# A change to a kernel

A Trainium2 kernel in Tile. Each change is traced through the code before it is run; then its result is given, and at the end why.

## The inputs

From the reference program:

~~~python
D_MODEL = 1024
BATCH = 1
SEQ = 256
DEPTH = 1
PLE_DIM = 256
EPS = 1e-6
SSD_HEADS = 16
SSD_HEAD_DIM = 64
SSD_INNER = SSD_HEADS * SSD_HEAD_DIM
SSD_GROUPS = 2
SSD_STATE = 64
SSD_CONV = 4
SSD_CHUNK = 128
SSD_CONV_CH = SSD_INNER + 2 * SSD_GROUPS * SSD_STATE
ATT_HEADS = 16
ATT_HEAD_DIM = 64
ATT_INNER = ATT_HEADS * ATT_HEAD_DIM
MOBA_BLOCK = 256
MOBA_TOPK = 3
MOBA_QCHUNK = 16
ROPE_THETA = 10000.0
IN_SPLITS = (SSD_INNER, SSD_CONV_CH, SSD_HEADS, ATT_INNER, ATT_INNER, ATT_INNER, D_MODEL, D_MODEL)
IN_WIDTH = 7440
N_GROUPS = 4
EXPERTS_PER_GROUP = 8
TOPK_IN_GROUP = 2
D_EXPERT = 256
kernel_name = "hybrid_ssd_moba_hiermoe_block"
~~~

The reference program's inputs, by name, type and shape:

~~~text
x: float32 [1, 256, 1024]
p: float32 [1, 1, 256, 256]
positions: int32 [1, 256]
attn_norm_w: float32 [1, 1024]
w_in: float32 [1, 1024, 7440]
conv_w: float32 [1, 4, 1280]
conv_b: float32 [1, 1280]
dt_bias: float32 [1, 16]
a_log: float32 [1, 16]
d_skip: float32 [1, 16]
ssd_norm_w: float32 [1, 1024]
w_ssd_out: float32 [1, 1024, 1024]
w_attn_out: float32 [1, 1024, 1024]
w_out: float32 [1, 1024, 1024]
moe_norm_w: float32 [1, 1024]
w_router_group: float32 [1, 1024, 4]
b_router_group: float32 [1, 4]
w_router_expert: float32 [1, 1024, 32]
b_router_expert: float32 [1, 32]
w_exp_gate: float32 [1, 4, 8, 1024, 256]
w_exp_up: float32 [1, 4, 8, 1024, 256]
w_exp_down: float32 [1, 4, 8, 256, 1024]
ple_norm_w: float32 [1, 1024]
w_ple: float32 [1, 256, 1024]
w_ple_gate: float32 [1, 1024, 1024]
final_norm_w: float32 [1024]
~~~

## The kernel

This version passes the check below. Parts that the changes do not touch are left out, as marked.

~~~python
from collections import deque
import numpy as np
import concourse.bass as bass
import concourse.tile as tile
from concourse import mybir
from concourse.bass import ds
F32 = mybir.dt.float32
F32R = mybir.dt.float32r
BF16 = mybir.dt.bfloat16
I32 = mybir.dt.int32
U32 = mybir.dt.uint32
AF = mybir.ActivationFunctionType
OP = mybir.AluOpType
AX = mybir.AxisListType
ET = mybir.EngineType
PSUM = bass.MemoryType.PSUM
DRAM = bass.MemoryType.DRAM
P = 128
D = 1024
S = 256
NT = S // P
NK = D // P
NE = 32
CAP = 32
PREFETCH = {100: 4, 108: 1, 130: 4, 140: 2, 150: 2, 158: 1, 168: 1, 170: 1, 171: 5}
SPLIT_AHEAD = 2
SPLIT_UNTIL = 32
LOAD_AHEAD = 4
LOAD_UNTIL = 26
NPRE = 25
FIRST = 1
SCORES_FIRST = 200
NT1 = ((6, 0), (7, 0))
OUT_ACT = 384
EARLY_SPLITS = 5
SPLIT_FIRST = 260
PLE_AT = 72
EMBED_AT = 6
MAXOV = 16
EPS = 1e-6
NPAGE = 26
NQUART = 4
BIG = -1.0e30
MAGIC = 12582912.0
IN_CHUNKS = (
    [("t0", 2304, 464), ("bc", 2048, 256), ("x0", 1024, 512), ("x1", 1536, 512)]
    + [(f"t{i}", 2304 + 464 + 448 * (i - 1), 448) for i in range(1, 6)]
    + [("t6", 5008, 384)]
    + [("z0", 0, 512), ("z1", 512, 512)]
    + [("gs0", 5392, 512), ("gs1", 5904, 512), ("ga0", 6416, 512), ("ga1", 6928, 512)]
)
def columns(widths):
    at, o = {}, 0
    for n, w in widths:
        at[n] = (o, w)
        o += w
    return at, o
CST, CSTW = columns((("slot1", 32), ("io32", 32), ("gid", 32), ("io16", 16), ("eid", 1), ("r32", 8)))
PAR, PARW = columns((("mnw", 8), ("pnw", 8), ("br", 36)))
EARLY, EARLYW = columns((("triu", 128), ("zero", 128), ("cmask", 128), ("ones", 128), ("invf", 32),
                         ("cw", 40), ("cb", 10), ("snw", 8), ("dskip", 8), ("alog", 16), ("dtb", 16)))
CSAW = EARLY["cw"][0]
def two_over_pi_parts():
# ... lines 64 to 68 left out
    for _ in range(6):
        q = Fraction(2) ** (e - 11)
        n = r // q
        parts.append(float(n * q))
        r -= n * q
        e -= 11
    return parts
def split_row_blocks(w, cols):
    out = []
    for c0, cw in cols:
        for h in range(2):
            out.append(w[h * 512:(h + 1) * 512, c0:c0 + cw].reshape(4, P, cw).transpose(1, 0, 2).reshape(-1))
    return np.concatenate(out)
def rows_apart(w):
    e, r, c = w.shape
    return np.ascontiguousarray(w.reshape(e, r // P, P, c).transpose(0, 2, 1, 3)).reshape(e, r, c)
def feature_cols(v):
    return v.reshape(-1, P).T
def halves_apart(w):
    e, r, c = w.shape
    return np.ascontiguousarray(w.reshape(e, 2, P, 2, c // 2).transpose(0, 2, 3, 1, 4)).reshape(e, 2 * r, c // 2)
# ... lines 90 to 94 left out
    def put(n, v):
        m, d = (CST, c) if n in CST else (EARLY, ca)
        d[:, m[n][0]:m[n][0] + m[n][1]] = v
# ... lines 98 to 146 left out
def build(tc, nc, A, out):
    from contextlib import ExitStack
    with ExitStack() as ctx:
        ctx.enter_context(tc.manual_schedule(engines={ET.SP}))
        emit(ctx, tc, nc, A, out)
def emit(ctx, tc, nc, A, out):
    V, SC, PE, G, SP = nc.vector, nc.scalar, nc.tensor, nc.gpsimd, nc.sync
    kp = ctx.enter_context(tc.tile_pool(name="keep", bufs=1))
    sm = ctx.enter_context(tc.tile_pool(name="small", bufs=2))
    pgp = ctx.enter_context(tc.tile_pool(name="pages", bufs=NPAGE))
    qp = ctx.enter_context(tc.tile_pool(name="quarter", bufs=NQUART))
    psp = ctx.enter_context(tc.tile_pool(name="psum", bufs=1, space=PSUM))
    drp = ctx.enter_context(tc.tile_pool(name="dram", bufs=1, space=DRAM))
    def pg(shape, name, dt=F32):
        return pgp.tile([P] + shape, dt, tag="pg", name=name)
    def qt(shape, name, dt=F32):
        return qp.tile([P] + shape, dt, tag="qt", name=name)
    def acc(name, n=2):
        return [psp.tile([P, 512], F32, tag="acc", name=f"{name}_{i}", bufs=4) for i in range(n)]
    def ps1(shape, name, parts=P, dt=F32):
        return psp.tile([parts] + shape, dt, tag="s", name=name, bufs=2)
    def ps2(shape, name, parts=P, dt=F32):
        return psp.tile([parts] + shape, dt, tag="pt", name=name, bufs=1)
    def ps3(shape, name, parts=P):
        return psp.tile([parts] + shape, F32, tag="o", name=name, bufs=1)
    mm = lambda o, l, r, start, stop: PE.matmul(o, l, r, start=start, stop=stop, skip_group_check=True)
    def mmh(o, l, r, start, stop):
        with tc.high_priority(offset=FIRST):
            mm(o, l, r, start, stop)
    def late(f):
        return lambda *a, **k: tc.keep_in_program_order(f(*a, **k))
    cst = kp.tile([P, CSTW], F32, name="cst")
    par = kp.tile([P, PARW], F32, name="par")
    C = lambda n: cst[:, CST[n][0]:CST[n][0] + CST[n][1]]
    R = lambda n: par[:, PAR[n][0]:PAR[n][0] + PAR[n][1]]
    x_sb = pg([NT, D], "x_sb")
    early = pg([2048], "early")
    E_ = lambda n: early[:, EARLY[n][0]:EARLY[n][0] + EARLY[n][1]]
    eo = [EARLYW]
    def et(shape, parts=P):
        n = int(np.prod(shape))
        a = early[0:parts, eo[0]:eo[0] + n]
        eo[0] += n
        assert eo[0] <= 2048
        if len(shape) == 1:
            return a
        names = "abcd"[:len(shape)]
        return a.rearrange(f"p ({' '.join(names)}) -> p {' '.join(names)}", **dict(zip(names, shape)))
    xn = pg([NT, D], "xn")
    ident = kp.tile([P, P], F32, name="ident")
    anb = pg([D], "anb")
    for c in range(2):
        SP.dma_start(x_sb[:, 0, 512 * c:512 * c + 512], A["x"][0:P, 512 * c:512 * c + 512])
    SP.dma_start(anb[0:1], A["anw"])
    SP.dma_start(ident, A["ident"])
    def spread(row, ones, name):
        for c, o in enumerate(acc(name)):
            mm(o, ones, row[0:1, 512 * c:512 * c + 512], True, True)
            SC.copy(row[:, 512 * c:512 * c + 512], o)
    blocks = []
    off = 0
    for n, c0, cw in IN_CHUNKS:
        for h in range(2):
            blocks.append((n, h, "w_in", off, cw))
            off += P * 4 * cw
    for src in ("w_so", "w_ao"):
        for c in range(2):
            for h in range(2):
                blocks.append((f"{src}{c}", h, src, (c * 2 + h) * P * 2048, 512))
    for h in range(2):
        for c in range(2):
            blocks.append((f"w_o{c}", h, "w_o", (c * 2 + h) * P * 2048, 512))
    raws, his, los = {}, {}, {}
    def w_load(b):
        n, h, src, off, cw = blocks[b]
        t = pg([4, cw], f"wr{b}")
        raws[b] = t
        tf = t.rearrange("p k c -> p (k c)")
        for o, n in ((0, 2 * cw), (2 * cw, 2 * cw)) if b == 0 else ((0, 4 * cw),):
            SP.dma_start(tf[:, o:o + n], bass.AP(tensor=A[src].tensor, offset=A[src].offset + off + o,
                                                 ap=[[4 * cw, P], [1, n]]))
    def split(hi, lo, raw, pieces, scales=None):
        n = raw.shape[1]
        if scales is not None:
            for i in range(n):
                sc = scales[:, i:i + 1]
                SC.activation(hi[:, i], raw[:, i], AF.Copy, scale=sc)
                V.scalar_tensor_tensor(lo[:, i], raw[:, i], sc, hi[:, i].bitcast(F32), op0=OP.mult, op1=OP.subtract)
            return
        st = n // pieces
        for i in range(pieces):
            split_rows(hi, lo, raw, slice(i * st, (i + 1) * st))
    def split_rows(hi, lo, raw, s):
        SC.copy(hi[:, s], raw[:, s])
        V.tensor_tensor(lo[:, s], raw[:, s], hi[:, s].bitcast(F32), op=OP.subtract)
    def w_split(b):
        cw = blocks[b][4]
        his[b], los[b] = pg([4, cw], f"wh{b}", F32R), pg([4, cw], f"wl{b}", F32R)
        with tc.high_priority(offset=SPLIT_FIRST if b > 2 else 1):
            split(his[b], los[b], raws.pop(b), 2)
    w_load(0)
    SP.dma_start(x_sb[:, 1, :], A["x"][P:2 * P, :])
    w_load(1)
    pos_i = kp.tile([P, NT], I32, name="pos_i")
    rank_c = kp.tile([P, 2 * P], BF16, name="rank_c")
    SP.dma_start(early[:, CSAW:EARLYW], A["par1"])
    SP.dma_start(early[:, 0:CSAW], A["csa"])
    SP.dma_start(pos_i, A["pos"])
    mhalf = kp.tile([P, 4], F32, name="mhalf")
    G.memset(xn[0:1, 1, 0:P], 1.0)
    G.memset(mhalf, -0.5)
    def rms_inv(ss, n, scale, eps, name, E=V):
        v = sm.tile([P, n], F32, name="v" + name, tag="rv")
        r = sm.tile([P, n], F32, name="r" + name, tag="rr")
        E.tensor_scalar(v, ss, scale, eps, op0=OP.mult, op1=OP.add)
        G.tensor_tensor(r, v, mhalf[:, 0:n], op=OP.pow)
        return r
    hT_hi, hT_lo = pg([NK, S], "hT_hi", F32R), pg([NK, S], "hT_lo", F32R)
    inv1 = {}
    def norm_factor(t):
        if t == 0:
            ss = sm.tile([P, 2], F32, name="ss0")
            SC.activation(xn[:, t, 0:512], x_sb[:, t, 0:512], AF.Square, accum_out=ss[:, 0:1])
            V.tensor_tensor_reduce(out=xn[:, t, 512:D], in0=x_sb[:, t, 512:D], in1=x_sb[:, t, 512:D], scale=1.0,
                                   scalar=0.0, op0=OP.mult, op1=OP.add, accum_out=ss[:, 1:2])
            tot = sm.tile([P, 1], F32, name="tot0")
            V.tensor_tensor(tot, ss[:, 0:1], ss[:, 1:2], op=OP.add)
        else:
# ... lines 275 to 277 left out
            tot = sm.tile([P, 1], F32, name="tot1")
            SC.activation(pg([D], "sq1"), x_sb[:, t, :], AF.Square, accum_out=tot)
        inv1[t] = rms_inv(tot, 1, 1.0 / D, EPS, f"a{t}")
    def norm_scale(t):
        for j in range(2):
            s = slice(512 * j, 512 * j + 512)
            if t:
                SC.activation(xn[:, t, s], xn[:, t, s], AF.Copy, scale=inv1[t])
            else:
                V.scalar_tensor_tensor(xn[:, t, s], x_sb[:, t, s], inv1[t], anb[:, s], op0=OP.mult, op1=OP.mult)
    def norm_transpose(t, j, between=lambda: None):
        ts_ = slice(t * P, (t + 1) * P)
        pt = ps1([4, P], f"hTp{t}{j}")
        for k4 in range(4):
            k = 4 * j + k4
            PE.transpose(pt[:, k4, :], xn[:, t, k * P:(k + 1) * P], ident)
        between()
        ks = slice(4 * j, 4 * j + 4)
        SC.copy(hT_hi[:, ks, ts_], pt)
        V.tensor_tensor(hT_lo[:, ks, ts_], pt, hT_hi[:, ks, ts_].bitcast(F32), op=OP.subtract)
    start = tc.manual_schedule(engines={ET.PE, ET.Activation, ET.DVE})
    start.__enter__()
    def row_splits(b):
        his[b], los[b] = (pg([4, blocks[b][4]], f"w{i}{b}", F32R) for i in "hl")
        rows = iter(range(4))
        def some_rows():
            i = next(rows)
            split_rows(his[b], los[b], raws[b], slice(i, i + 1))
            if i == 3:
                raws.pop(b)
        return some_rows
# ... lines 309 to 318 left out
    CW = lambda tap, f: cwh[:, tap * 10 + f:tap * 10 + f + 1]
    CB = lambda f: cwh[:, 40 + f:41 + f]
    trig = {}
    def emit_trig():
        W = NT * 32
# ... lines 324 to 329 left out
        posf = sm.tile([P, NT], F32, name="posf", tag="posf")
# ... lines 331 to 338 left out
        V.tensor_scalar(rd, pr, MAGIC, MAGIC, op0=OP.add, op1=OP.subtract)
        V.tensor_tensor(pr, pr, rd, op=OP.subtract)
# ... lines 341 to 343 left out
        V.tensor_scalar(r2, q, MAGIC, MAGIC, op0=OP.add, op1=OP.subtract)
        V.tensor_tensor(q, q, r2, op=OP.subtract)
# ... lines 346 to 353 left out
    T = {}
    def fm_chunk(b0, nf, rhs_hi, rhs_lo, name):
        ps = [t.rearrange("p (f s) -> p f s", f=2) for t in acc(name, nf // 2)]
        for h in range(2):
            ensure(b0 + h)
            hi, lo = his[b0 + h], los[b0 + h]
            for k4 in range(4):
                k = 4 * h + k4
                for f in range(nf):
                    fs = slice(f * P, (f + 1) * P)
                    st = k == 0 and f % 2 == 0
                    o = ps[f // 2][:, f % 2, :]
                    mmh(o, hi[:, k4, fs], rhs_hi[:, k, :], st, False)
                    mmh(o, hi[:, k4, fs], rhs_lo[:, k, :], False, False)
                    mmh(o, lo[:, k4, fs], rhs_hi[:, k, :], False, k == NK - 1)
                yield
            his.pop(b0 + h), los.pop(b0 + h)
        T[name] = ps
    def tm_chunk(b0, cw, name):
        ps = acc(name)
        order = [(h, t) for h in range(2) for t in range(NT)]
# ... lines 375 to 394 left out
        T[name] = ps
    loaded, splitted = [2], [2]
    def ensure(b, ahead=None):
        if ahead is None:
            ahead = SPLIT_AHEAD if b < SPLIT_UNTIL else 1
        while splitted[0] <= min(b + ahead, len(blocks) - 1):
            while loaded[0] <= min(splitted[0] + (LOAD_AHEAD if b < LOAD_UNTIL else 1), len(blocks) - 1):
                w_load(loaded[0])
                loaded[0] += 1
            w_split(splitted[0])
            splitted[0] += 1
    def conv_silu(ps, raw, u, f0, nf, name):
        for i in range(nf // 2):
            SC.copy(raw[:, 2 * i:2 * i + 2], ps[i])
        for f in range(nf):
            SC.activation(u[:, f, :], ps[f // 2][:, f % 2, :], AF.Identity, scale=CW(3, f0 + f), bias=CB(f0 + f))
        for f in range(nf):
            for d in (1, 2, 3):
                V.scalar_tensor_tensor(u[:, f, d:S], raw[:, f, 0:S - d], CW(3 - d, f0 + f), u[:, f, d:S],
                                       op0=OP.mult, op1=OP.add)
        SC.activation(raw, u, AF.Tanh)
        V.scalar_tensor_tensor(u, raw, 1.0, u, op0=OP.add, op1=OP.mult)
    def ev_bc():
        ssd_s = pg([4, 512], "ssd_s")
        T["ssd_s"] = ssd_s
        raw = ssd_s[:, 0].rearrange("p (f s) -> p f s", f=2)
        T["bc"] = ssd_s[:, 1].rearrange("p (f s) -> p f s", f=2)
        conv_silu(T.pop("ps_bc"), raw, T["bc"], 8, 2, "bc")
    def ev_x(c):
        if c == 0:
            T["xraw"] = pg([NK, S], "xraw")
            T["xs"] = pg([NK, S], "xsT")
        s = slice(4 * c, 4 * c + 4)
        conv_silu(T.pop(f"ps_x{c}"), T["xraw"][:, s], T["xs"][:, s], 4 * c, 4, f"x{c}")
        if c == 1:
            T.pop("xraw")
    def ev_t(i):
        ps = T.pop(f"ps_t{i}")
        cw = dict((n, w) for n, _, w in IN_CHUNKS)[f"t{i}"]
        a = 0
        if i == 0:
            for t in range(NT):
                V.tensor_tensor(T["dtv"][:, t], ps[t][:, 0:16], E_("dtb"), op=OP.add)
            a = 16
        g = 448 * i
        while a < cw:
            w = g // D
            if w not in T:
                T[w] = pg([NT, D], f"qkv{w}")
            n = min(cw - a, D - g % D)
            for t in range(NT):
                SC.copy(T[w][:, t, g % D:g % D + n], ps[t][:, a:a + n])
            a += n
            g += n
    def ev_z(c):
        ps = T.pop(f"ps_z{c}")
        if c == 0:
            T["gz"] = pg([NK, S], "gz")
        for i in range(2):
            g = T["gz"][:, 4 * c + 2 * i:4 * c + 2 * i + 2]
            SC.activation(g, ps[i], AF.Tanh, scale=0.5)
            V.scalar_tensor_tensor(g, g, 1.0, ps[i], op0=OP.add, op1=OP.mult)
    def ev_g(n, c):
        ps = T.pop(f"ps_{n}{c}")
        if c == 0:
            T["t" + n] = pg([NK, S], "t" + n)
        for i in range(2):
            SC.activation(T["t" + n][:, 4 * c + 2 * i:4 * c + 2 * i + 2], ps[i], AF.Tanh, scale=0.5)
    def dt_chain():
        n = NT * 16
        v = T["dtv"].rearrange("p a b -> p (a b)")
        t_ = lambda nm: et([n])
        ab, u, d, s, z, q = (t_("dt_" + c) for c in "audszq")
        V.scalar_tensor_tensor(ab, v, -1.0, v, op0=OP.mult, op1=OP.max)
        SC.activation(u, ab, AF.Exp, scale=-1.0)
        V.tensor_scalar(d, u, 2.0, None, op0=OP.add)
        V.reciprocal(d, d)
        V.tensor_tensor(s, u, d, op=OP.mult)
        V.tensor_tensor(z, s, s, op=OP.mult)
        V.tensor_scalar(q, z, 2.0 / 17, None, op0=OP.mult)
        for c in (15, 13, 11, 9, 7, 5, 3):
            V.scalar_tensor_tensor(q, q, 2.0 / c, z, op0=OP.add, op1=OP.mult)
        V.scalar_tensor_tensor(q, q, 2.0, s, op0=OP.add, op1=OP.mult)
        dt = et([NT, 16])
        V.scalar_tensor_tensor(dt.rearrange("p a b -> p (a b)"), v, 0.0, q, op0=OP.max, op1=OP.add)
        na = et([16])
        late(SC.activation)(na, E_("alog"), AF.Exp)
        dA = et([NT, 16])
        V.scalar_tensor_tensor(dA, dt, -1.0, na[:, None, :].to_broadcast([P, NT, 16]), op0=OP.mult, op1=OP.mult)
        T["dt"], T["dA"] = dt, dA
    def ssd():
# ... lines 486 to 503 left out
        scr = drp.tile([16, NT, P], F32, name="scr")
        SP.dma_start(scr, acT)
        LT = []
        for c in range(NT):
            t = pg([16, P], f"LT{c}")
            ap = bass.AP(tensor=scr.tensor, offset=scr.offset + c * P, ap=[[0, P], [S, 16], [1, P]])
            SP.dma_start(t, ap)
            LT.append(t)
        yield
        cb = T["ssd_s"][:, 2].rearrange("p (c g s) -> p c g s", c=NT, g=2)
        for g in range(2):
            pcb = ps1([NT, P], f"cb{g}")
            gs = slice(64 * g, 64 * g + 64)
            for c in range(NT):
                cs = slice(c * P, c * P + P)
                mm(pcb[:, c, :], bc[gs, 0, cs], bc[gs, 1, cs], True, True)
            SC.copy(cb[:, :, g, :], pcb)
        pb = ps2([P], "btok")
# ... lines 522 to 536 left out
        XC = pg([NT, D], "XC")
# ... lines 538 to 559 left out
        for _ in range(4):
# ... lines 561 to 581 left out
    def ssd_norm():
# ... lines 583 to 593 left out
        sc_ = sm.tile([P, 4], F32, name="ssqc", bufs=1)
        V.tensor_copy(sc_.rearrange("p (g t) -> p g t", g=2), pss[:, :, :, 0])
        inv = rms_inv(sc_, 4, 1.0 / 512, 4 * EPS, "ssd")
        for _ in range(3):
# ... lines 598 to 601 left out
        hi, lo = pg([NK, S], "yn_hi", F32R), pg([NK, S], "yn_lo", F32R)
# ... lines 603 to 636 left out
    def attention():
        qT, kT, v = T.pop("r0"), T.pop("r1"), T.pop(2)
        OT_hi, OT_lo = pg([NK, S], "OT_hi", F32R), pg([NK, S], "OT_lo", F32R)
        ex = {}
        def scores(f):
            s = [ps1([3 * P], f"sc{2 * f + hh}") for hh in range(2)]
            for a, n in ((0, P), (P, S)):
                for hh in (1, 0):
                    b = slice(64 * hh, 64 * hh + 64)
                    o = s[hh][:, a:a + n]
                    if (a, hh) == (0, 1):
                        mm(o, qT[b, f, a:a + P], kT[b, f, 0:n], True, True)
                    else:
                        with tc.high_priority(offset=SCORES_FIRST):
                            tc.keep_in_program_order(mm(o, qT[b, f, a:a + P], kT[b, f, 0:n], True, True))
            m, nm, su = (sm.tile([P, 4], F32, name=f"{n}{f}", tag=n, bufs=3) for n in ("m", "nm", "su"))
            for hh in range(2):
                e = ex[2 * f + hh] = qt([3 * P], f"e{2 * f + hh}")
                V.tensor_tensor_reduce(out=e[:, 0:P], in0=s[hh][:, 0:P], in1=cm0, scale=1.0, scalar=-3.0e38,
                                       op0=OP.add, op1=OP.max, accum_out=m[:, 2 * hh:2 * hh + 1])
                V.tensor_tensor_reduce(out=e[:, P:], in0=s[hh][:, P:], in1=cm1, scale=1.0, scalar=-3.0e38,
                                       op0=OP.add, op1=OP.max, accum_out=m[:, 2 * hh + 1:2 * hh + 2])
            V.tensor_scalar(nm, m, -0.125, None, op0=OP.mult)
            for hh in range(2):
                e = ex[2 * f + hh]
                for c, r in enumerate((slice(0, P), slice(P, 3 * P))):
                    i = 2 * hh + c
                    SC.activation(e[:, r], e[:, r], AF.Exp, scale=0.125, bias=nm[:, i:i + 1], accum_out=su[:, i:i + 1])
            V.reciprocal(su, su)
            for hh in range(2):
# ... lines 667 to 669 left out
        def trans(h):
            pt = ps2([3, P], f"eT{h}")
            for j in range(3):
                PE.transpose(pt[:, j, :], ex[h][:, j * P:(j + 1) * P], ident)
            (SC.copy if h % 2 else V.tensor_copy)(ex[h].rearrange("p (a b) -> p a b", a=3), pt)
        def pv(f):
            o = ps3([S], f"o{f}")
            for j in range(2):
                for hh in (1, 0):
                    h = 2 * f + hh
                    r = (0, S) if j == 0 else (S, 3 * P)
                    i = mm(o[64 * hh:64 * hh + 64, j * P:S], v[:, j, 64 * h:64 * h + 64], ex[h][:, r[0]:r[1]],
                           j == 0, j == 1)
                    if (j, hh) != (0, 1):
                        tc.keep_in_program_order(i)
            del ex[2 * f], ex[2 * f + 1]
            SC.copy(OT_hi[:, f, :], o)
            V.tensor_tensor(OT_lo[:, f, :], o, OT_hi[:, f, :].bitcast(F32), op=OP.subtract)
        for f in range(9):
            if f < 8:
                scores(f)
                yield
                yield
            if f:
                trans(2 * f - 2)
                yield
                trans(2 * f - 1)
                yield
                pv(f - 1)
                yield
        T["OT_hi"], T["OT_lo"] = OT_hi, OT_lo
    EW = {}
    PG_ORDER = [(0, 0), (0, 1), (1, 0), (1, 1)]
    pgraw, tail = [], {}
    nload = [0]
    def expert_load(e, w):
        if w[0] == "d":
            if w != "d1":
                EW["d", e] = pg([4, 512], f"wd{e}")
            r = slice(2 * int(w[1]), 2 * int(w[1]) + 2) if w[1:] else slice(0, 4)
            SP.dma_start(EW["d", e][:, r], A["w_d"][e].rearrange("(p r) d -> p r d", r=4)[:, r])
        else:
            if w[1:] != "1":
                EW[w[0], e] = pg([NK, 256], f"w{w[0]}{e}")
            r = slice(4 * int(w[1]), 4 * int(w[1]) + 4) if w[1:] else slice(0, NK)
            SP.dma_start(EW[w[0], e][:, r], A["w_" + w[0]][e].rearrange("(p k) f -> p k f", k=NK)[:, r])
    def ple_load():
        tail["wple"] = pg([2, D], "wple")
        SP.dma_start(tail["wple"], A["w_ple"].rearrange("(k p) d -> p k d", p=P))
    def rows_load():
        page = pg([D + 2 * NT * 256], "rows")
        tail["pin"] = page[:, 0:NT * 256].rearrange("p (t f) -> p t f", t=NT)
        SP.dma_start(tail["pin"], A["p"].rearrange("(t p) f -> p t f", p=P))
        tail["fnw"] = page[:, NT * 256:NT * 256 + D]
        SP.dma_start(tail["fnw"][0:1], A["fnw"])
        tail["pT"] = page[:, NT * 256 + D:].rearrange("p (k s) -> p k s", k=2)
        G.memset(tail["pT"][0:1, 0, 0:P], 1.0)
    def ple_gate_load(kh, c):
        raw = pg([4, 512], f"pgr{kh}{c}")
        SP.dma_start(raw.rearrange("p k c -> p (k c)"),
                     bass.AP(tensor=A["w_pg"].tensor, offset=A["w_pg"].offset + (2 * c + kh) * P * 2048,
                             ap=[[2048, P], [1, 2048]]))
        pgraw.append(raw)
    queue = deque((expert_load, 4 * q + j, w) for q in range(NE // 4) for w in "gud" for j in range(4))
    for _ in range(8):
        queue.pop()
    queue.extend((expert_load, NE - 4 + j, w) for w in ("u0", "u1", "d0", "d1") for j in range(4))
    queue.insert(PLE_AT, (ple_load,))
    queue.insert(PLE_AT, (rows_load,))
    queue.extend((ple_gate_load, kh, c) for kh, c in PG_ORDER)
    def prefetch(n):
        for _ in range(min(n, len(queue))):
            f, *a = queue.popleft()
            f(*a)
            nload[0] += 1
    sides = deque()
    def step(n=1):
        for _ in range(n):
            while sides:
                try:
                    next(sides[0])
                    break
                except StopIteration:
                    sides.popleft()
    step_no = [0]
    PRE = PREFETCH
    def tick():
        step()
        step_no[0] += 1
        prefetch(PRE.get(step_no[0], 0))
    def run(gen):
        for _ in gen:
            tick()
    b = 0
    T["dtv"] = kp.tile([P, NT, 16], F32, name="dtv")
    for n, c0, cw in IN_CHUNKS:
        if n[0] == "t":
            run(tm_chunk(b, cw, "ps_" + n))
            if n == "t0":
                xn = anb = None
                start.__exit__(None, None, None)
        else:
            run(fm_chunk(b, cw // P, hT_hi, hT_lo, "ps_" + n))
        b += 2
        if n == "bc":
            ev_bc()
        elif n[0] == "x":
            ev_x(int(n[1]))
            if n == "x1":
                sides.append(ssd())
        elif n[0] == "t":
            ev_t(int(n[1:]))
            if n == "t0":
                ensure(2, EARLY_SPLITS)
                for t, n in ((cst, "cst"), (par, "par"), (rank_c, "rank_c")):
                    SP.dma_start(t, A[n])
                late(V.tensor_scalar)(cwh, early[:, CSAW:CSAW + 50], 0.5, None, op0=OP.mult)
                dt_chain()
                emit_trig()
            if n == "t2":
                sides.append(rope(0))
            if n == "t4":
                sides.append(rope(1))
            if n == "t6":
                sides.append(attention())
        elif n[0] == "z":
            ev_z(int(n[1]))
            if n == "z1":
                sides.appendleft(ssd_norm())
        else:
            ev_g(n[:2], int(n[2]))
    hT_hi = hT_lo = None
    for c in range(2):
        run(fm_chunk(b, 4, T["yn_hi"], T["yn_lo"], f"ps_so{c}"))
        b += 2
        for i, ps in enumerate(T.pop(f"ps_so{c}")):
            o = T["tgs"][:, 4 * c + 2 * i:4 * c + 2 * i + 2]
            V.scalar_tensor_tensor(o, o, 1.0, ps, op0=OP.add, op1=OP.mult)
    T.pop("yn_hi"), T.pop("yn_lo")
    while sides:
        step()
    mT = []
    for c in range(2):
        mT.append(pg([2, 4, S], f"mT{c}", F32R))
        run(fm_chunk(b, 4, T["OT_hi"], T["OT_lo"], f"ps_ao{c}"))
        b += 2
        ta, ts_ = T["tga"], T["tgs"]
        for i, ps in enumerate(T.pop(f"ps_ao{c}")):
            s = slice(4 * c + 2 * i, 4 * c + 2 * i + 2)
            V.scalar_tensor_tensor(ta[:, s], ta[:, s], 1.0, ps, op0=OP.add, op1=OP.mult)
            V.tensor_tensor(ta[:, s], ta[:, s], ts_[:, s], op=OP.add)
            d = mT[c][:, :, 2 * i:2 * i + 2]
            SC.copy(d[:, 0], ta[:, s])
            V.tensor_tensor(d[:, 1], ta[:, s], d[:, 0].bitcast(F32), op=OP.subtract)
    for n in ("tga", "tgs", "OT_hi", "OT_lo"):
        T.pop(n)
    wrw = qt([NK, 64], "wrw")
    G.memset(wrw, 0.0)
    SP.dma_start(wrw[:, :, 0:36], A["wr"])
    V.tensor_tensor(wrw[:, :, 0:36], wrw[:, :, 0:36], R("mnw")[:, :, None].to_broadcast([P, NK, 36]), op=OP.mult)
    psos = {(t, 512 * c): a for t in range(NT) for c, a in enumerate(acc(f"pso{t}"))}
    psos[1, 768] = ps1([256], "pso1q")
    def out_proj(h, t, a, n, k4s):
        c = a // 512
        bb = b + 2 * h + c
        cols = slice(a - 512 * c, a - 512 * c + n)
        hi, lo = his[bb], los[bb]
        for k4 in k4s:
            k = 4 * h + k4
            o = psos[t, a][:, 0:n]
            ts_ = slice(t * P, (t + 1) * P)
            mm(o, mT[h][:, 0, k4, ts_], hi[:, k4, cols], k == 0, False)
            mm(o, mT[h][:, 0, k4, ts_], lo[:, k4, cols], False, False)
            mm(o, mT[h][:, 1, k4, ts_], hi[:, k4, cols], False, k == NK - 1)
            if k4 % 2:
                tick()
    for c in range(2):
        ensure(b + c)
        for t in range(NT):
            for a, n in ((512, 256), (768, 256)) if (t, c) == (1, 1) else ((512 * c, 512),):
                out_proj(0, t, a, n, range(4))
        his.pop(b + c), los.pop(b + c)
    mT[0] = None
    trisb, onesb = rank_c[:, 0:P], rank_c[:, P:2 * P]
    lg = kp.tile([P, NT, 40], F32, name="lg")
    G.memset(lg[:, :, 4:8], BIG)
    mk = kp.tile([P, NT, NE], BF16, name="mk")
    comb = kp.tile([P, NT, NE], F32, name="comb")
    rk1 = kp.tile([P, NT, NE], F32, name="rk1")
    fac = kp.tile([P, NT, 2], F32, name="fac")
    nov_i = kp.tile([1, 1], I32, name="nov")
    def tn(shape, name, dt=F32, bufs=2):
        return sm.tile([P] + shape, dt, name=name, tag=name.rstrip("01"), bufs=bufs)
    half = lambda c: slice(512 * c, 512 * c + 512)
    ssm = [kp.tile([P, 2 + t], F32, name=f"ssm{t}") for t in range(NT)]
    xmT, plg, invm, top = {}, {}, {}, {}
    def x_mid(t, a, n):
        s = slice(a, a + n)
        V.scalar_tensor_tensor(x_sb[:, t, s], psos[t, a][:, 0:n], 0.5, x_sb[:, t, s],
                               op0=OP.mult, op1=OP.add)
    def x_square(t, a, n, i):
        SC.activation(qt([n], f"sqm{t}{i}"), x_sb[:, t, a:a + n], AF.Square, accum_out=ssm[t][:, i:i + 1])
    def x_trans(t, k0, n):
        pt = ps1([n, P], f"xmT{t}{k0}")
        for i in range(n):
            PE.transpose(pt[:, i, :], x_sb[:, t, (k0 + i) * P:(k0 + i + 1) * P], ident)
        xT = qt([n, P], f"xmTs{t}{k0}")
        SC.copy(xT, pt)
        for i in range(n):
            xmT[t, k0 + i] = xT[:, i]
    def x_logits(t, ks):
        if ks[0] == 0:
            plg[t] = (ps2 if t else ps3)([64], f"plg{t}")
        for k in ks:
            mm(plg[t], xmT.pop((t, k)), wrw[:, k, :], k == 0, k == NK - 1)
    def x_inv(t):
        sst = tn([1], f"sst{t}")
        V.tensor_reduce(sst, ssm[t], axis=AX.X, op=OP.add)
        invm[t] = rms_inv(sst, 1, 1.0 / D, EPS, f"m{t}")
    def x_fac(t):
        V.tensor_scalar(fac[:, t, 0:1], invm[t], 0.5, None, op0=OP.mult)
        V.scalar_tensor_tensor(fac[:, t, 1:2], invm[t], 0.5, invm[t], op0=OP.mult, op1=OP.mult)
# ... lines 892 to 915 left out
    def rank(t):
        prk = (ps2 if t else ps3)([NE], f"prk{t}")
        if t:
            mm(prk, onesb, mk[:, 0, :], True, False)
        mm(prk, trisb, mk[:, t, :], t == 0, True)
        V.scalar_tensor_tensor(rk1[:, t, :], prk, 1.0, mk[:, t, :], op0=OP.add, op1=OP.mult)
# ... lines 922 to 927 left out
        ge, gs = tn([4], f"ge{t}"), tn([1], f"gs{t}")
# ... lines 929 to 935 left out
        V.scalar_tensor_tensor(gs, d2, 1.0, gs, op0=OP.add, op1=OP.mult)
        yield
        V.reciprocal(gs, gs)
        V.scalar_tensor_tensor(oh2, oh2, d2, oh1, op0=OP.mult, op1=OP.add)
        yield
        V.tensor_scalar(comb[:, t, :], oh2, gs, None, op0=OP.mult)
    def weave(*gens):
        gens = list(gens)
        while gens:
            for g in list(gens):
                try:
                    next(g)
                except StopIteration:
                    gens.remove(g)
# ... lines 950 to 960 left out
        for _ in range(4):
            yield
        V.tensor_reduce(total, pm, axis=AX.X, op=OP.add)
# ... lines 964 to 966 left out
    def select(sel, q, t):
        V.tensor_tensor(sel[:, t], rk1[:, t, 4 * q:4 * q + 4, None].to_broadcast([P, 4, CAP]),
                        C("slot1")[:, None, :].to_broadcast([P, 4, CAP]), op=OP.is_equal)
    def new_sel(q):
        return sm.tile([P, NT, 4, CAP], F32, name=f"sel{q}", tag="sel", bufs=2)
    def flat(sel, t):
        return sel[:, t].rearrange("p e c -> p (e c)")
    def gather_tiles(n, name):
        return [a[:, 0:4 * n].rearrange("p (k n) -> p k n", k=4) for a in acc("gat" + name)]
    def gather_mm(pgts, t, rhs):
        for k in range(NK):
            mm(pgts[k // 4][:, k % 4, :], x_sb[:, t, k * P:(k + 1) * P], rhs, t + k % 4 == 0, t == NT - 1)
    def gather_out(dst, pgts, ks, E):
        k, n = ks[0], len(ks)
        o = pgts[k // 4][:, k % 4:k % 4 + n]
        if E is V:
            V.tensor_tensor(dst(k, k + n), o, R("mnw")[:, k:k + n, None].to_broadcast(list(o.shape)), op=OP.mult)
        else:
            for i in range(n):
                SC.activation(dst(k + i, k + i + 1)[:, 0], o[:, i], AF.Copy, scale=R("mnw")[:, k + i:k + i + 1])
# ... lines 987 to 1007 left out
    for _ in range(5):
# ... lines 1009 to 1018 left out
    mT = None
# ... lines 1020 to 1043 left out
    for _ in count_rounds():
        pass
    pgts = psos = wrw = None
    def gather(dst, rhs_of, n, name, E=V):
        pgts = gather_tiles(n, name)
        for t in range(NT):
            gather_mm(pgts, t, rhs_of(t))
        gather_out(dst, pgts, range(4), V)
        gather_out(dst, pgts, range(4, 8), E)
    def gather_quad(q):
        if q == 1 or q % 2 == 0:
            hTg["page"] = pg([NK, 256], f"hTg{q}")
        g, sel = hTg["page"][:, :, P * (q % 2):P * (q % 2) + P], new_sel(q)
        for t in range(NT):
            select(sel, q, t)
        gather(lambda a, b: g[:, a:b], lambda t: flat(sel, t), P, str(q), SC)
        hTg[q] = (lambda k: g[:, k]), sel
    def factors(sel, n, name):
        pf = ps3([2], "pf" + name, parts=n)
        for t in range(NT):
            mm(pf, sel(t), fac[:, t, :], t == 0, t == NT - 1)
        f = sm.tile([P, 2], F32, name="f" + name, tag="f", bufs=2)
        V.tensor_copy(f[0:n], pf)
        return f
    def hidden(pgu, f, n, name, hq=None, wait=lambda: None):
        hq = qt([512], "hq" + name) if hq is None else hq
        hd = hq[:, 0:256]
# ... lines 1071 to 1075 left out
        for c in range(2):
            PE.transpose(pt[:, c, :], hd[0:n, c * P:(c + 1) * P], ident[0:n, 0:n])
        hT = hq[:, 256:512].rearrange("p (c n) -> p c n", c=2)
        SC.copy(hT[:, :, 0:n], pt)
        return hT
    def weights_T(sq, sw, n, name):
        pw = ps2([NT, P], "swT" + name, parts=n)
        for t in range(NT):
            PE.transpose(pw[:, t, :], sq[:, t * n:(t + 1) * n], ident)
        sw = sw.rearrange("p (t n) -> p t n", t=NT)
        SC.copy(sw[0:n], pw)
        return sw
    ys = []
    def scatter(sw, y, n, name):
        before = ys[0] if ys else x_sb
        if not ys:
            ys.append(pg([NT, D], "y_sb"))
        for t in range(NT):
            for c, po in enumerate(acc(f"sca{name}{t}")):
                s = slice(512 * c, 512 * c + 512)
                mm(po, sw[0:n, t, :], y[c][0:n], True, True)
                V.tensor_tensor(ys[0][:, t, s], before[:, t, s], po, op=OP.add)
    def combine_weights(q, sel):
        sq = qt([512], f"selw{q}")
        for t in range(NT):
            V.tensor_tensor(sq[:, t * P:(t + 1) * P].rearrange("p (e c) -> p e c", e=4), sel[:, t],
                            comb[:, t, 4 * q:4 * q + 4, None].to_broadcast([P, 4, CAP]), op=OP.mult)
        sw = weights_T(sq, sq[:, 256:512], P, str(q))
        return sw, factors(lambda t: flat(sel, t), P, str(q))
    def down(q, n, py, hT):
        for c in range(2):
            for j in range(4):
                mm(py[n][32 * j:32 * j + 32, :], hT[:, c, 32 * j:32 * j + 32],
                   EW["d", 4 * q + j][:, 2 * n + c, :], c == 0, c == 1)
        if n:
            for j in range(4):
                EW.pop(("d", 4 * q + j))
    def quad(q, between=lambda: None, inside=lambda: None, wait=lambda: None):
        if q:
            gather_quad(q)
        g, sel = hTg.pop(q)
        if q % 2:
            hTg.pop("page")
        es = range(4 * q, 4 * q + 4)
        pgu = ps1([512], f"gu{q}")
        for i, w in enumerate("gu"):
            if (q, i) == (7, 1):
                sw, f = combine_weights(q, sel)
            for k in range(NK):
                if (i, k) == (1, 4):
                    inside()
                for j in range(4):
                    mm(pgu[32 * j:32 * j + 32, 256 * i:256 * i + 256], g(k)[:, 32 * j:32 * j + 32],
                       EW[w, 4 * q + j][:, k, :], k == 0, k == NK - 1)
            for j in range(4):
                EW.pop((w, 4 * q + j))
            prefetch(4 - (q == 0))
        if q == 0:
            hT0.clear()
        if q < 7:
            sw, f = combine_weights(q, sel)
        g = None
        between()
        hT = hidden(pgu, f, P, str(q), wait=wait)
        if q == 7:
            return sw, hT
        py = acc(f"py{q}")
        down(q, 0, py, hT), down(q, 1, py, hT)
        prefetch(4)
        y = [qt([512], f"ye{q}{c}") for c in range(2)]
        for c in range(2):
            (V.tensor_copy if c else SC.copy)(y[c], py[c])
        scatter(sw, y, P, str(q))
    def load_rounds():
        return nc.values_load(nov_i, min_val=0, max_val=MAXOV - 1,
                              skip_runtime_bounds_check_because="512 choices fill at most 15 rounds beyond the first")
    def overflow_rounds(nov):
        page, wpage = pg([4, 512], "opage"), pg([4, 512], "owpage")
        with tc.If(nov > 0):
            with tc.For_i(0, nov, 1) as it:
# ... lines 1156 to 1188 left out
                V.tensor_copy(lsi, pl[0:1, :])
                e = nc.values_load(lsi[0:1, ds(it, 1)], engines=[ET.SP, ET.DVE], min_val=0, max_val=NE - 1,
                                   skip_runtime_bounds_check_because="an index of an expert")
                cur = sm.tile([P, NT, 2], F32, name="ocur", bufs=1)
                off = sm.tile([P, 1], F32, name="ooff", bufs=1)
# ... lines 1194 to 1199 left out
                for t in range(NT):
                    V.tensor_scalar(so[:, t], slots, cur[:, t, 0:1], None, op0=OP.is_equal)
                    V.tensor_scalar(work[:, 192 + t * CAP:192 + (t + 1) * CAP], so[:, t], cur[:, t, 1:2], None, op0=OP.mult)
                gather(lambda a, b: g[:, a:b], lambda t: so[:, t], CAP, "o")
                pgu = acc("guo", 1)[0][0:CAP]
                for i, w in enumerate(("w_g", "w_u")):
                    for k2 in range(0, NK, 2):
                        ow = wpage[:, k2 // 2].rearrange("p (k f) -> p k f", k=2)
                        SP.dma_start(ow, A[w][ds(e, 1)].rearrange("a (p k) f -> p (a k) f", k=NK)[:, k2:k2 + 2, :])
                        for k in range(2):
                            mm(pgu[:, 256 * i:256 * i + 256], g[:, k2 + k, :], ow[:, k, :], k2 + k == 0, k2 + k == NK - 1)
                sw = weights_T(work[:, 192:192 + NT * CAP], work[:, 256:512], CAP, "o")
                f = factors(lambda t: so[:, t], CAP, "o")
                hT = hidden(pgu, f, CAP, "o", hq)
                for n in range(2):
                    s = slice(512 * n, 512 * n + 512)
                    py = acc(f"pyo{n}", 1)[0][0:CAP]
                    for c in range(2):
                        ow = wpage[:, 2 * n + c]
                        SP.dma_start(ow, A["w_d"][ds(e, 1)].rearrange("a (p r) d -> p (a r) d", r=4)[:, 2 * n + c, :])
                        mm(py, hT[:, c, 0:CAP], ow, c == 0, c == 1)
                        SC.copy(y[0:CAP], py)
                    for t in range(NT):
                        po = acc(f"scao{n}{t}", 1)[0]
                        mm(po, sw[0:CAP, t, :], y[0:CAP], True, True)
                        V.tensor_tensor(ys[0][:, t, s], ys[0][:, t, s], po, op=OP.add)
    half = lambda c: slice(512 * c, 512 * c + 512)
    pe_, pps = {}, {}
    def embed():
        pin, wple, pT = tail["pin"], tail.pop("wple"), tail["pT"]
        spread(tail["fnw"], pT[0:1, 0, 0:P], "fnw")
        ppt = ps2([2, S], "ppT")
        for k in range(2):
            for t in range(NT):
                PE.transpose(ppt[:, k, t * P:(t + 1) * P], pin[:, t, k * P:(k + 1) * P], ident)
        SC.copy(pT, ppt)
        pe = pe_[0] = pg([NT, D], "pemb")
        def piece(t, c, ks=(0, 1)):
            if (t, c) not in pps:
                pps[t, c] = acc(f"pp{t}{c}", 1)[0]
            for k in ks:
                mm(pps[t, c], pT[:, k, t * P:(t + 1) * P], wple[:, k, half(c)], k == 0, k == 1)
        def piece_out(t, c):
            SC.activation(pe[:, t, half(c)], pps.pop((t, c)), AF.Copy, scale=0.5)
        return piece, piece_out
    for q in range(7):
        if q == EMBED_AT:
            piece, piece_out = embed()
            nov = load_rounds()
        quad(q)
    while queue:
        prefetch(1)
    y_sb = ys[0]
    pe_ = pe_[0]
    in_order = lambda: tc.manual_schedule(engines={ET.PE, ET.Activation, ET.DVE, ET.Pool})
    ends = [in_order()]
    ends[-1].__enter__()
    def other_rounds():
        ends.pop().__exit__(None, None, None)
        overflow_rounds(nov)
        ends.append(in_order())
        ends[-1].__enter__()
    po = {}
    def scatter7(t, c):
        po[t, c] = acc(f"sca7{t}{c}", 1)[0]
        mm(po[t, c], sw[:, t, :], y[c], True, True)
    def add7(t, c):
        V.tensor_tensor(y_sb[:, t, half(c)], y_sb[:, t, half(c)], po.pop((t, c)), op=OP.add)
    x3_hi, x3_lo = pg([NK, S], "x3_hi", F32R), pg([NK, S], "x3_lo", F32R)
    def x3_T(t, j):
        pt = ps1([4, P], f"x3T{t}{j}")
        for k4 in range(4):
            k = 4 * j + k4
            PE.transpose(pt[:, k4, :], y_sb[:, t, k * P:(k + 1) * P], ident)
        d = (slice(None), slice(4 * j, 4 * j + 4), slice(t * P, (t + 1) * P))
        return d, pt
    def x3_out(d, pt):
        SC.copy(x3_hi[d], pt)
        V.tensor_tensor(x3_lo[d], pt, x3_hi[d].bitcast(F32), op=OP.subtract)
    gw = {}
    def gate_hi(kh, c, rows):
        if (kh, c) not in gw:
            gw[kh, c] = [pg([4, 512], f"pg{i}{kh}{c}", F32R) for i in "hl"]
        raw = pgraw[PG_ORDER.index((kh, c))]
        for i in rows:
            SC.activation(gw[kh, c][0][:, i], raw[:, i], AF.Copy, scale=R("pnw")[:, 4 * kh + i:4 * kh + i + 1])
    def gate_lo(kh, c, rows):
        hi, lo = gw[kh, c]
        raw = pgraw[PG_ORDER.index((kh, c))]
        for i in rows:
            sc = R("pnw")[:, 4 * kh + i:4 * kh + i + 1]
            V.scalar_tensor_tensor(lo[:, i], raw[:, i], sc, hi[:, i].bitcast(F32), op0=OP.mult, op1=OP.subtract)
    def gate_rows(kh, c, rows):
        gate_hi(kh, c, rows)
        gate_lo(kh, c, rows)
    pgate = {}
    def ple_gate(t, a, n, kh, passes=((0, 1, 2),)):
        if (t, a) not in pgate:
            pgate[t, a] = acc(f"pgate{t}{a}", 1)[0] if a < 768 else ps3([512], "pgateq")
        o = pgate[t, a][:, 0:n]
        ts_, s = slice(t * P, (t + 1) * P), slice(a % 512, a % 512 + n)
        hi, lo = gw[kh, a // 512]
        for ps in passes:
            for k4 in range(4):
                k = 4 * kh + k4
                for p in ps:
                    mm(o, (x3_lo if p == 1 else x3_hi)[:, k, ts_], (lo if p == 2 else hi)[:, k4, s],
                       k == p == 0, k == NK - 1 and p == 2)
    inv3 = {}
    def inverse3(t):
        ss = tn([1], f"ss3{t}")
        SC.activation(junk[:, t], y_sb[:, t, :], AF.Square, accum_out=ss)
        inv = rms_inv(ss, 1, 1.0 / D, EPS, f"p{t}")
        inv3[t] = tn([1], f"hinv{t}")
        V.tensor_scalar(inv3[t], inv, 0.5, None, op0=OP.mult)
    fnw = tail["fnw"]
    fin, ssf, fac3 = {}, {}, {}
    def gated(t, a, n):
        if t not in fin:
            fin[t], ssf[t] = pg([2, D], f"fin{t}"), []
        SC.activation(fin[t][:, 0, a:a + n], pgate[t, a][:, 0:n], AF.Tanh, scale=inv3[t])
    def add_gated(t, a, n, between=lambda: None):
        s = slice(a, a + n)
        th = fin[t][:, 0, s]
        V.scalar_tensor_tensor(th, th, 1.0, pe_[:, t, s], op0=OP.add, op1=OP.mult)
        between()
        V.tensor_tensor(y_sb[:, t, s], y_sb[:, t, s], th, op=OP.add)
    def squares(t, a, n):
        s = slice(a, a + n)
        ssf[t].append(tn([1], f"ssf{t}{a}", F32, 1))
        SC.activation(fin[t][:, 0, s], y_sb[:, t, s], AF.Square, accum_out=ssf[t][-1])
    def mean_square(t, i):
        u = tn([1], f"vf{t}{i}")
        V.tensor_scalar(u, ssf[t][i], 1.0 / D, fac3[t] if i else EPS, op0=OP.mult, op1=OP.add)
        fac3[t] = u
    def out_factor(t):
        r = tn([1], f"rf{t}")
        G.tensor_tensor(r, fac3[t], mhalf[:, 0:1], op=OP.pow)
        return r
    def times_fnw(t, a, n, E):
        s = slice(a, a + n)
        E.tensor_tensor(fin[t][:, 1, s], y_sb[:, t, s], fnw[:, s], op=OP.mult)
    def put_out(t, inv):
        for s in (slice(0, OUT_ACT), slice(OUT_ACT, D)):
            o = fin[t][:, 0, s]
            if s.start:
                V.tensor_scalar(o, fin[t][:, 1, s], inv, None, op0=OP.mult)
            else:
                SC.activation(o, fin[t][:, 1, s], AF.Copy, scale=inv)
            SP.dma_start(out[t * P:(t + 1) * P, s], o)
    def two_pieces():
        piece(0, 0), piece_out(0, 0)
        piece(0, 1), piece_out(0, 1)
    sw, hT = quad(7, other_rounds, two_pieces, lambda: piece(1, 0))
    piece_out(1, 0)
    py = acc("py7")
    y = [qt([512], f"ye7{c}") for c in range(2)]
    piece(1, 1, (0,))
    down(7, 0, py, hT)
    SC.copy(y[0], py[0])
    piece(1, 1, (1,))
    piece_out(1, 1)
    piece = None
    for t in range(NT):
        scatter7(t, 0)
        add7(t, 0)
    d00 = x3_T(0, 0)
    x3_out(*d00)
    down(7, 1, py, hT)
    d10 = x3_T(1, 0)
    SC.copy(y[1], py[1])
    x3_out(*d10)
    for t in range(NT):
# ... lines 1373 to 1377 left out
    add7(1, 1)
    hT = sw = y = py = None
    gate_hi(0, 1, range(4))
    ple_gate(0, 0, 512, 0, ((0, 1),))
# ... lines 1382 to 1427 left out
def kernel(**inputs):
    import concourse.bacc as bacc
    from concourse.bass_utils import run_bass_kernel_spmd
    nc = bacc.Bacc("TRN2", target_bir_lowering=False, num_devices=1, dynamic_dma_scratch_size=128)
    arrays = lay_out(inputs)
    aps = {n: nc.dram_tensor("in_" + n, v.shape, mybir.dt.from_np(v.dtype), kind="ExternalInput").ap()
           for n, v in arrays.items()}
    out = nc.dram_tensor("out", (S, D), F32, kind="ExternalOutput").ap()
    with tile.TileContext(nc, schedule_with_timeline_sim=True) as tc:
        build(tc, nc, aps, out)
    r = run_bass_kernel_spmd(nc, [{"in_" + n: np.ascontiguousarray(v) for n, v in arrays.items()}], core_ids=[0])
    return r.results[0]["out"].reshape(1, S, D)
~~~

## The check

Each version is built for the chip and then run in the instruction-level simulator with its race detector on. The run must end, and the outputs must be finite and agree with the reference within bounds. A version can fail by a data race, a semaphore race, a deadlock, NaN or inf, wrong values, a read of memory that it has not written, or a refusal by the build. The simulator fills memory that was never written with NaN and refuses most reads of bytes that still belong to an earlier tile. Tile gives a tile its slot at its first write; tiles of one tag take their slots in the order in which the code first writes them, while other ready work may be reordered; a deadlock over slots is found when the kernel is built. The race detector takes semaphore waits and drains, with what follows from them, as order. Queue order serves between TensorE's matmuls and transposes, except in the row-tile case below; on another engine it does not order a compute instruction's write after an earlier compute instruction's read, whatever the distance. It also counts as data races, when nothing orders them, two engines on one PSUM bank and 32-partition quadrant, reads included; two matmuls from different row tiles of one tiling mode into one bank and quadrant; and two Pool instructions in which different Q7 cores both read or both write the same 16 partitions, the cores being counted from each operand's start partition. A wait on an engine's compute instruction covers its earlier compute instructions. Most reads of SBUF or PSUM bytes last written under another tensor's name are refused, padding included.

## Change 1, to the kernel above

~~~diff
--- before.py
+++ after.py
@@ -35,7 +35,6 @@
 EARLY_SPLITS = 5
 SPLIT_FIRST = 260
 PLE_AT = 72
-EMBED_AT = 6
 MAXOV = 16
 EPS = 1e-6
 NPAGE = 26
@@ -698,7 +697,7 @@
                 pv(f - 1)
                 yield
         T["OT_hi"], T["OT_lo"] = OT_hi, OT_lo
-    EW = {}
+    EW, FW = {}, {}
     PG_ORDER = [(0, 0), (0, 1), (1, 0), (1, 1)]
     pgraw, tail = [], {}
     nload = [0]
@@ -730,7 +729,14 @@
                      bass.AP(tensor=A["w_pg"].tensor, offset=A["w_pg"].offset + (2 * c + kh) * P * 2048,
                              ap=[[2048, P], [1, 2048]]))
         pgraw.append(raw)
+    def first_load(i):
+        FW[i] = pg([4, 2, 256], f"wf{i}")
+        for j in range(4):
+            SP.dma_start(FW[i][:, j], A["w_g"][j].rearrange("(p k) f -> p k f", k=NK)[:, 2 * i:2 * i + 2])
     queue = deque((expert_load, 4 * q + j, w) for q in range(NE // 4) for w in "gud" for j in range(4))
+    for _ in range(4):
+        queue.popleft()
+    queue.extendleft((first_load, 3 - i) for i in range(4))
     for _ in range(8):
         queue.pop()
     queue.extend((expert_load, NE - 4 + j, w) for w in ("u0", "u1", "d0", "d1") for j in range(4))
@@ -1126,10 +1132,14 @@
                     inside()
                 for j in range(4):
                     mm(pgu[32 * j:32 * j + 32, 256 * i:256 * i + 256], g(k)[:, 32 * j:32 * j + 32],
-                       EW[w, 4 * q + j][:, k, :], k == 0, k == NK - 1)
-            for j in range(4):
-                EW.pop((w, 4 * q + j))
-            prefetch(4 - (q == 0))
+                       FW[k // 2][:, j, k % 2] if (q, i) == (0, 0) else EW[w, 4 * q + j][:, k, :], k == 0, k == NK - 1)
+                if (q, i, k % 2) == (0, 0, 1):
+                    FW.pop(k // 2)
+                    prefetch(1)
+            if (q, i) != (0, 0):
+                for j in range(4):
+                    EW.pop((w, 4 * q + j))
+                prefetch(2 if q == 0 else 4)
         if q == 0:
             hT0.clear()
         if q < 7:
@@ -1242,11 +1252,12 @@
         def piece_out(t, c):
             SC.activation(pe[:, t, half(c)], pps.pop((t, c)), AF.Copy, scale=0.5)
         return piece, piece_out
-    for q in range(7):
-        if q == EMBED_AT:
-            piece, piece_out = embed()
-            nov = load_rounds()
+    for q in range(6):
         quad(q)
+    piece, piece_out = embed()
+    nov = load_rounds()
+    quad(6)
+    piece(0, 0), piece_out(0, 0)
     while queue:
         prefetch(1)
     y_sb = ys[0]
@@ -1347,10 +1358,9 @@
             else:
                 SC.activation(o, fin[t][:, 1, s], AF.Copy, scale=inv)
             SP.dma_start(out[t * P:(t + 1) * P, s], o)
-    def two_pieces():
-        piece(0, 0), piece_out(0, 0)
+    def one_piece():
         piece(0, 1), piece_out(0, 1)
-    sw, hT = quad(7, other_rounds, two_pieces, lambda: piece(1, 0))
+    sw, hT = quad(7, other_rounds, one_piece, lambda: piece(1, 0))
     piece_out(1, 0)
     py = acc("py7")
     y = [qt([512], f"ye7{c}") for c in range(2)]
~~~

### Trace

**Step 1. The diff, hunk by hunk.**
- `EMBED_AT` is deleted; the loop over `range(7)` was the printed reader.
- `FW` is added beside `EW`: a dict of tiles of tag `pg`.
- `first_load(i)` is added: a `[P,4,2,256]` page filled by four SP DMAs. Four head entries of `queue` are replaced by four `first_load` entries.
- In `quad`, at (q,i)=(0,0), the moving operand comes from `FW`; each second k pops a page and calls `prefetch(1)`. After u of q=0 the call is `prefetch(2)`.
- The main loop becomes `range(6)`, `embed`, `load_rounds`, `quad(6)`, then `piece(0, 0), piece_out(0, 0)` ahead of the remaining loads. This touches one `acc` bank and the page `pemb`.
- `two_pieces` becomes `one_piece`.

**Step 2. Is the queue order right?**
The generator lists q=0 as g(0..3), u(0..3), d(0..3). Four `popleft` calls remove g(0..3). `extendleft` receives 3,2,1,0 and pushes each to the left, so the head reads `first_load` 0,1,2,3. The length stays 96. The eight `pop` calls still take the u and d entries of q=7, and the inserts at 72 land where they did. `f, *a = queue.popleft()` with `(first_load, 3 - i)` calls `first_load` with one integer. The order closes.

**Step 3. Do the FW bytes equal the old operand?**
The old operand was `EW["g", j][:, k, :]`, filled from `A["w_g"][j]` viewed as `(p k) f -> p k f`, k=8. Now `FW[i][:, j]` takes `[:, 2 * i:2 * i + 2]` of that view, shape [128,2,256] on both sides.
- k=0 reads `FW[0][:, j, 0]`, filled from column block 0.
- k=3 reads `FW[1][:, j, 1]`, filled from 2·1+1=3.
- k=7 reads `FW[3][:, j, 1]`, filled from 7.

Each operand is [128,256] fp32 in SBUF with unit step, legal for TensorE. Start partitions and the output `pgu[32j:32j+32, 0:256]` are unchanged, as are start and stop. Each page is 4·2·256=2048 floats, the size of the old g page and of `early`. All four j blocks are written before a matmul reads them, because Tile orders each read after the DMA that wrote it. The values agree.

**Step 4. Does anything still ask for `EW["g", 0..3]`?**
In `quad`, the conditional expression picks `FW` only at (0,0), and Python evaluates only that branch. The pop loop is guarded by `(q, i) != (0, 0)`. For i=1 the key is `("u", j)`, loaded by queue items 4 to 7. `overflow_rounds` reads its weights from `A[w]`. No printed reader remains without its entry.

**Step 5. Do the prefetch totals still load each weight in time?**
The `PREFETCH` values sum to 4+1+4+2+2+1+1+1+5=21: four FW, four u, four d of q=0, and nine of q=1. At q=0, old was 3+3+4=10; new is 4×1+2+4=10. For q=1..6 it is 12 each, 72. With the 21 topped up to `NPRE` = 25 before `quad(0)`, after `quad(6)` 25+10+72=107 items are loaded, out of 96−8+16+2+4=110. Items 98 to 101 are d0 of q=7, items 102 to 105 are d1 and item 106 is the first `ple_gate_load`. Three remain, all `ple_gate_load`. The `while queue` loop takes them as before. The plan is equal at each quad boundary.

**Step 6. Can the earlier loads in q=0 deadlock over pages?**
The question is whether `prefetch(1)` can wait for a page that is freed only later in SP's order. After k=1, `FW.pop(0)` drops page 0; its readers are the eight matmuls of k=0,1, already issued. The load then takes one page. The same holds at k=3, 5 and 7: one freed, one taken. So page use within g never exceeds its level at entry to `quad(0)`, a level the preceding code already reached. After g it is one higher than before the change, yet no page is first written before u ends; `combine_weights` uses tag `qt`. After u four pages go and two are loaded, giving the old count before `y_sb` and `hTg1`. The SP loads issued in g take pages freed by earlier matmuls. No cycle is found here.

**Step 7. Can `pemb` before the last loads overfill the pages?**
`pemb` gets its slot at `piece_out(0, 0)`, formerly in q=7 after its g pages were released. In the steady state of q=1 to 6, loaded minus consumed is 35−12=23 items, with `x_sb`, `y_sb` and the `hTg` page at most 26 pages. After `quad(6)`, the 23 items are `rows`, `wple`, four g, eight halves of u, eight of d and the first gate page; they are 15 pages. With the three others that is 18. `pemb` makes 19 and the other three gate pages make 22. This is below the steady level, so the 26 slots hold. `x3_hi` and `x3_lo` come after q=7's weights are released. The page order closes by this count.

**Step 8. Is the early piece free to run, and on safe PSUM?**
`piece(0, 0)` needs `pT`, `wple` and one `acc` bank. `SC.copy(pT, ppt)` is in `embed`, before `quad(6)`; `wple` is item 73, loaded long before. Its bank follows the scatter banks of q=6, which VectorE drains by `tensor_tensor`. Then `gat7` takes two of four banks. `pp00` is released by the ACT copy of `piece_out`, which depends on nothing in q=7. The in-order section begins later and cannot be required for that release. Two matmuls with k==0 and k==1 cover 512 fp32 columns, one bank, as the Trainium skill's PSUM page limits a matmul; the first sets start. Tile serialises different engines on the bank.

**Step 9. Names and rebinding.**
`piece_out` writes the local `pe`, so the later `pe_ = pe_[0]` does no harm. `pps.pop((0, 0))` occurs once. `one_piece` writes (0,1); (1,0) and (1,1) are unchanged. The four pieces of `pe` are each written once before `add_gated`. `nov` is still loaded before `quad(6)`, and the `If` section still follows. ACT writing `pemb` outside the manual section is ordered by Tile's dependencies before its readers.

**Step 10. What is not shown.**
Left-out top-level lines before `quad(0)` allocate `hT0` and may read `nload`; they are unchanged, and the first 25 loads keep their counts and page sizes.

**Step 11. Weighing.**
No fault was followed to an end. The riskiest new access is the SP load taking the slot freed by `FW.pop(k // 2)`; it closes because one page is released directly before each `prefetch(1)`. The second is `pemb` ahead of the last three gate loads, closed by the total of 22, below the 26 slots. The forecast is that the version passes, with some doubt left for unseen allocations.

Verdict before the run: it passes the check (chance of passing: 91 in 100).

### Result

The version passed the check. It also gave the right result on a Trainium2 chip.

## Why change 1 passed

A near version deadlocked:

~~~text
DeadlockException: Deadlock detected!
Tile gato_0_4564 (needed by I-4511, BassTileConditionalBlock from kernel.py::1164) is waiting for a slot of tag 'acc' of pool 'psum' (bufs=4); only 1 of that tag's slots is held (by pp10_0_4490), but this control-flow block can't start until as many are free as its body uses.
If the tiles on a line above must be live at the same time, raise bufs= for their tag or give some of them another tag.
  line 1447, in kernel: with tile.TileContext(nc, schedule_with_timeline_sim=True) as tc:
~~~

From that version to this one (the hunks that bear on the fault; 5 others are left out):

~~~diff
--- before.py
+++ after.py
@@ -1359,8 +1359,7 @@
                 SC.activation(o, fin[t][:, 1, s], AF.Copy, scale=inv)
             SP.dma_start(out[t * P:(t + 1) * P, s], o)
-    def some_pieces():
+    def one_piece():
         piece(0, 1), piece_out(0, 1)
-        piece(1, 0, (0,))
-    sw, hT = quad(7, other_rounds, some_pieces, lambda: piece(1, 0, (1,)))
+    sw, hT = quad(7, other_rounds, one_piece, lambda: piece(1, 0))
     piece_out(1, 0)
     py = acc("py7")
~~~

The place most likely to break is PSUM tag `acc` (`bufs=4`) at the conditional block. `quad` calls `inside()` before `between()`, and `between` is `other_rounds`, which reaches `tc.If(nov > 0)`. By the message, that block starts only when as many `acc` slots are free as its body uses. This deciding rule comes from the message.

In this version every piece opened before the block is also closed: `piece(0, 0), piece_out(0, 0)` after `quad(6)`, and `piece(0, 1), piece_out(0, 1)` in `one_piece`. `piece(1, 0)` is opened only by the `wait` passed to `hidden`, which is called after `between()`.

The near version ran `piece(1, 0, (0,))` in `some_pieces`. Its bank `pp10` could be released only by `piece_out(1, 0)`, which in the in-order section reopened behind the block stands on ACT behind `hidden`'s copy of its `pt` tile, and that tile (bufs=1) is first written after the block's own `pt` tiles. The message names both sides: `gato_0` needed, one slot held by `pp10`. With three of the four slots free the block still could not start, so by that rule the body uses all four. Of the lines that differ, the `some_pieces` hunk accounts for the message; a run of that hunk alone was not run. No program came of that build.

The trace in hindsight. One sentence of step 7 is false: `x3_hi` and `x3_lo` do not come after all of q=7's weights are released, since `x3_out(*d00)` first writes them before `down(7, 1, py, hT)`, which still reads the four d pages. The eight g and u pages of q=7 are released by then, so the two pages fit and the step's conclusion stands. Recounted: 25 loads before q=0, 10 in q=0, 72 later, 107 of 110; 15 load pages, 22 with `x_sb`, `y_sb`, the `hTg` page, `pemb` and the other three gate pages.

Step 8 came nearest to deciding it, noting that `pp00` is released independently of q=7. It never counted the `acc` banks held at the `If`; step 9 says only that the section "still follows". So the real risk was half closed. The pass settles the doubt of step 10 about unseen page allocations; where `hidden` calls `wait` rests on left-out lines.

To carry over. When a change moves or splits accumulations around a Tile conditional block, list for each tag the tiles still held at the block that its body does not use, and check that they leave as many slots as its body uses, or else that enough of their releases come before it, since the block waits while such tiles hold slots that its body needs.
